# A change to a kernel

A Trainium2 kernel in Tile. Each change is traced through the code before it is run; then its result is given, and at the end why.

## The inputs

From the reference program:

~~~python
D_MODEL = 1024
BATCH = 1
SEQ = 256
DEPTH = 4
CTX_LEN = 256
GRID_W = 64
N_MIXERS = 3
N_SGU_LAYERS = (DEPTH + 2) // 3
N_RWKV_LAYERS = (DEPTH + 1) // 3
N_MLA_LAYERS = DEPTH // 3
RMS_EPS = 1e-6
SGU_WIDTH = 2 * D_MODEL
SGU_CHUNK = 128
SGU_GROUPS = 8
SGU_GROUP_W = SGU_WIDTH // SGU_GROUPS
RWKV_HEAD = 64
RWKV_WIDTH = D_MODEL
RWKV_HEADS = RWKV_WIDTH // RWKV_HEAD
RWKV_DECAY_LORA = 64
RWKV_ICLR_LORA = 64
RWKV_LN_EPS = 64e-5
RWKV_N_LERP = 6
MLA_HEADS = 16
MLA_NOPE = 128
MLA_ROPE = 64
MLA_QK_DIM = MLA_NOPE + MLA_ROPE
MLA_VDIM = 128
MLA_Q_RANK = 768
MLA_KV_RANK = 256
MLA_WIDTH = MLA_HEADS * MLA_VDIM
MLA_QBLOCK = 128
MLA_SCALE = MLA_QK_DIM ** -0.5
ROPE_BASE = 10000.0
ROPE_FREQS_PER_AXIS = MLA_ROPE // 4
kernel_name = 'hybrid_sgu_rwkv7_mla_dit_trunk'
~~~

The reference program's inputs, by name, type and shape:

~~~text
x: float32 [1, 256, 1024]
c: float32 [1, 1024]
ctx: float32 [1, 256, 1024]
c_ctx: float32 [1024]
ada_w: float32 [4, 1024, 3072]
ada_b: float32 [4, 3072]
sgu_w_in: float32 [2, 1024, 6144]
sgu_gain: float32 [2, 2048]
sgu_w_s: float32 [2, 8, 128, 128]
sgu_b_s: float32 [2, 8, 128]
sgu_w_out: float32 [2, 2048, 1024]
rwkv_mu: float32 [1, 6, 1024]
rwkv_w_in: float32 [1, 4, 1024, 1024]
rwkv_w_lora1: float32 [1, 2, 1024, 64]
rwkv_w_lora2: float32 [1, 2, 64, 1024]
rwkv_w0: float32 [1, 2, 1024]
rwkv_a_lora1: float32 [1, 2, 1024, 64]
rwkv_a_lora2: float32 [1, 2, 64, 1024]
rwkv_a0: float32 [1, 2, 1024]
rwkv_k_k: float32 [1, 1024]
rwkv_k_a: float32 [1, 1024]
rwkv_r_k: float32 [1, 16, 64]
rwkv_ln_gain: float32 [1, 1024]
rwkv_ln_bias: float32 [1, 1024]
rwkv_w_out: float32 [1, 1024, 1024]
mla_w_in: float32 [1, 1024, 3136]
mla_q_norm: float32 [1, 768]
mla_kv_norm: float32 [1, 256]
mla_w_uq: float32 [1, 768, 3072]
mla_w_ukv: float32 [1, 256, 4096]
mla_qk_gain_q: float32 [1, 192]
mla_qk_gain_k: float32 [1, 192]
mla_w_out: float32 [1, 2048, 1024]
~~~

## The kernel

This version passes the check below. Parts that the changes do not touch are left out, as marked.

~~~python
from contextlib import ExitStack
from itertools import chain as chained, islice
import numpy as np
import concourse.bass as bass
import concourse.tile as tile
from concourse import mybir
F32 = mybir.dt.float32
F32R = mybir.dt.float32r
AF = mybir.ActivationFunctionType
ALU = mybir.AluOpType
AX = mybir.AxisListType
PSUM = bass.MemoryType.PSUM
D = 1024
KD = 8
T = 512
RMS_EPS = 1e-6
def fm_tiles(w, kb, ob):
    n = w.shape[1] // (ob * 128)
    return np.ascontiguousarray(w.reshape(kb, 128, n, ob * 128).transpose(2, 1, 0, 3).reshape(n, 128, kb * ob * 128))
def tm_tiles(w, kc, nc=512):
    k, n = w.shape
    t = w.reshape(k // (128 * kc), kc, 128, n // nc, nc).transpose(3, 0, 2, 1, 4)
    return np.ascontiguousarray(t.reshape(-1, 128, kc * nc))
def cols(v):
    return v.reshape(-1, 128).T
def layout(inp):
# ... lines 27 to 29 left out
    o["xT"] = np.concatenate([a["ctx"][0], a["x"][0]], 0).T.reshape(KD, 128, T).transpose(1, 0, 2)
    o["cond"] = np.stack([cols(a["c_ctx"]), cols(a["c"][0])], -1)
    o["ada_w0"] = a["ada_w"][0].reshape(KD, 128, 6, 512).transpose(2, 1, 0, 3).reshape(6, 128, KD * 512)
    o["ada_wT"] = a["ada_w"][1:4].transpose(0, 2, 1).reshape(3, 12, 2, 128, D).transpose(0, 1, 3, 2, 4).reshape(3, 12, 128, 2 * D)
    o["condr"] = np.stack([a["c_ctx"], a["c"][0]])[None]
    o["ada_b"] = np.stack([cols(a["ada_b"][i]) for i in range(4)], 1)
    for j in range(2):
        w = a["sgu_w_in"][j]
# ... lines 38 to 48 left out
    for nm in "wa":
        o[f"rw_{nm}1"] = fm_tiles(a[f"rwkv_{nm}_lora1"][0].transpose(1, 0, 2).reshape(D, 128), 8, 1)
        o[f"rw_{nm}2"] = np.tile(a[f"rwkv_{nm}_lora2"][0].transpose(1, 0, 2), (2, 1, 1))
    o["rw_vec"] = np.stack([cols(a["rwkv_mu"][0, c]) for c in range(6)]
                           + [cols(a["rwkv_w0"][0, n]) for n in range(2)] + [cols(a["rwkv_a0"][0, n]) for n in range(2)]
                           + [cols(a["rwkv_" + nm][0]) for nm in ("k_k", "k_a", "r_k", "ln_gain", "ln_bias")], 1)
    t64 = np.arange(64)
    strict, incl = (t64[:, None] < t64[None, :]).astype(f), (t64[:, None] <= t64[None, :]).astype(f)
    o["masks"] = np.tile(np.concatenate([strict, incl], 1), (2, 1))
# ... lines 58 to 72 left out
    o["ml_vec"] = np.concatenate([cols(a["mla_q_norm"][0]), cols(a["mla_kv_norm"][0])]
                                 + [np.stack([g[0:128], np.tile(g[128:192], 2)], 1) for g in (gq, gk)], 1)
# ... lines 75 to 77 left out
    o["rope"] = np.stack([np.tile(fn(ang).astype(f).T, (4, 1)) for fn in (np.cos, np.sin)], 1)
# ... lines 79 to 85 left out
def body(tc, I, out):
    nc = tc.nc
    ctx = ExitStack()
    const = ctx.enter_context(tc.tile_pool(name="const", bufs=1))
    V, S, PE = nc.vector, nc.scalar, nc.tensor
    def ps(name, tag=None):
        tag = tag or env["ps"][0][0]
        return env["pp"].tile([128, 512], F32, tag=tag, name=name, bufs=dict(env["ps"])[tag])
    def pool(stack, name, **kw):
        return stack.enter_context(tc.tile_pool(name=name, bufs=1, reuse_waits="tile", **kw))
    def act_set(name):
        tc.keep_in_program_order(S.preload_act_table_set(name))
    def interleave(*flows):
        flows = [[0, *(f if isinstance(f, tuple) and len(f) else (f, 1000))] for f in flows]
        flows = [[d, iter(f), n] for d, f, n in flows]
        while flows:
            f = min(flows, key=lambda x: x[0] / x[2])
            f[0] += 1
            if next(f[1], flows) is flows:
                flows.remove(f)
    env = {}
    def at(name, dtype=F32, shape=(128, 512)):
        if shape[1] <= 256 and env["nb"]:
            return env["a"].tile(list(shape), dtype, tag="b", name=name, bufs=env["nb"])
        return env["a"].tile(list(shape), dtype, tag="a", name=name, bufs=env["na"])
    def small(name, shape, dtype=F32):
        return const.tile(list(shape), dtype, name=name)
    class phase:
        def __init__(self, name, na, npair, raw=3, nb=0, psum=(("ps", 8),), wn=2048, hi=2):
            self.name = name
            self.set = {"na": na, "npair": npair, "raw": raw, "nb": nb, "ps": psum, "wn": wn, "hi": hi}
        def __enter__(self):
            self.stack = ExitStack()
            env.update(self.set)
            env["w"] = pool(self.stack, "w" + self.name)
            env["a"] = pool(self.stack, "a" + self.name)
            env["pp"] = pool(self.stack, "p" + self.name, space=PSUM)
        def __exit__(self, *e):
            self.stack.close()
    def load(name, src, shape):
        t = const.tile(list(shape), F32, name=name)
        nc.sync.dma_start(out=t, in_=src)
        return t
    cond = load("cond", I["cond"], [128, KD, 2])
    xT = const.tile([128, KD, T], F32, name="xT")
    for k in range(KD):
        nc.sync.dma_start(out=xT[:, k, :], in_=I["xT"][:, k, :])
    ident = load("ident", I["ident"], [128, 128])
    sel2 = load("sel2", I["sel2"], [128, 2])
    ada_b = load("ada_b", I["ada_b"], [128, 4, 24])
    ones = const.tile([128, 128], F32, name="ones")
    nc.gpsimd.memset(ones, 1.0)
    eps = const.tile([128, 1], F32, name="eps")
    nc.gpsimd.memset(eps, RMS_EPS)
    def wload(src, n=None):
        return next(wparts(src, n))
    def wparts(src, n=None, parts=1):
        wp, size = env["w"], env["wn"]
        n = n or size
        raw = wp.tile([128, size], F32, tag="raw", name="raw", bufs=env["raw"])
        nc.sync.dma_start(out=raw[:, :n], in_=src)
        hi = wp.tile([128, size], F32R, tag="hi", name="hi", bufs=env["hi"])
        lo = wp.tile([128, size], F32R, tag="lo", name="lo", bufs=env["hi"])
        for i in range(0, n, n // parts):
            sl = slice(i, i + n // parts)
            S.copy(hi[:, sl], raw[:, sl])
            (nc.gpsimd if parts > 1 and i else V).tensor_tensor(lo[:, sl], raw[:, sl], hi[:, sl], ALU.subtract)
            if parts > 1:
                yield hi, lo
        yield hi, lo
    def silu_cond():
        scp = env["a"].tile([128, KD, 32], F32, tag="scp", name="scp")
        nc.gpsimd.memset(scp, 0.0)
        th = small("th", [128, KD, 2])
        S.activation(th, cond, AF.Tanh, scale=0.5)
        V.scalar_tensor_tensor(out=th, in0=th, scalar=1.0, in1=cond, op0=ALU.add, op1=ALU.mult)
        V.tensor_scalar(scp[:, :, 0:2], th, 0.5, None, ALU.mult)
        return scp
    mods = [const.tile([128, 24, 2], F32, name=f"mod{i}") for i in range(4)]
    def ada_load(chunks):
        raws = {}
        for n in chunks:
            for q in range(4):
                raws[n, q] = env["a"].tile([128, 2, T], F32, tag="p", name="adaw", bufs=env["npair"])
                nc.sync.dma_start(out=raws[n, q].rearrange("p k c -> p (k c)"), in_=I["ada_w0"][n, :, q * 1024:q * 1024 + 1024])
        return raws
    def ada_first(chunks, raws):
        pt = ps("adaT")
        for n in chunks:
            pm = ps("adap")
            for h in range(2):
                for kk in range(4):
                    k = h * 4 + kk
                    PE.matmul(pm[32 * kk:32 * kk + 32, :], scp[:, k, :], raws[n, k // 2][:, k % 2, :],
                              start=(h == 0), stop=(h == 1), tile_position=(0, 32 * kk))
            m4 = at("m4")
            S.copy(m4, pm)
            yield
            for q in range(4):
                f = n * 4 + q
                PE.matmul(pt[:, 2 * f:2 * f + 2], m4[:, q * 128:(q + 1) * 128], sel2, start=True, stop=True)
            f = slice(n * 4, n * 4 + 4)
            for c in range(2):
                V.tensor_tensor(mods[0][:, f, c], pt[:, 0:48].rearrange("p (f c) -> p f c", c=2)[:, f, c], ada_b[:, 0, f], ALU.add)
            if n in (2, 3):
                V.tensor_scalar(mods[0][:, f, :], mods[0][:, f, :], 1.0, None, ALU.add)
    def ada_rest():
        with ExitStack() as stack:
            p = pool(stack, "ada")
            scb = p.tile([128, 2, D], F32, name="scb")
            t = p.tile([128, 2, D], F32, tag="raw", name="t", bufs=2)
            nc.sync.dma_start(out=scb, in_=I["condr"].to_broadcast([128, 2, D]))
            S.activation(t, scb, AF.Tanh, scale=0.5)
            V.scalar_tensor_tensor(out=t, in0=t, scalar=1.0, in1=scb, op0=ALU.add, op1=ALU.mult)
            V.tensor_scalar(scb, t, 0.5, None, ALU.mult)
            junk = p.tile([128, D], F32, name="junk")
            for i in range(1, 4):
                m = mods[i]
                for t in range(12):
                    raw = p.tile([128, 2, D], F32, tag="raw", name="adaw", bufs=2)
                    nc.sync.dma_start(out=raw, in_=I["ada_wT"][i - 1, t].rearrange("p (f k) -> p f k", f=2))
                    for f in range(2):
                        for c in range(2):
                            if c or (i < 3 and (i < 2 or t < 8)):
                                V.scalar_tensor_tensor(out=junk, in0=raw[:, f, :], scalar=1.0, in1=scb[:, c, :], op0=ALU.mult,
                                                       op1=ALU.mult, accum_out=m[:, t * 2 + f, c:c + 1])
                    yield
                for c in range(2):
                    n = 24 if c or i < 2 else 16 if i < 3 else 0
                    if n:
                        V.tensor_tensor(m[:, 0:n, c], m[:, 0:n, c], ada_b[:, i, 0:n], ALU.add)
                        V.tensor_scalar(m[:, 8:16, c], m[:, 8:16, c], 1.0, None, ALU.add)
    accp = pool(ctx, "acc")
    state = {"acc": accp.tile([128, T], F32, name="acc"), "sq": lambda: at("h")}
    def sq_add(k, t0, t1=T, q=slice(0, 4)):
        cut = lambda t: t[:, t0:t1] if q == slice(0, 4) else t[:, t0:t1].rearrange("p (q t) -> p q t", q=4)[:, q]
        acc, x = cut(state["acc"]), cut(xT[:, k, :])
        if k == 0:
            S.activation(acc, x, AF.Square)
        else:
            sq = cut(state["sq"]())
            S.activation(sq, x, AF.Square)
            V.tensor_tensor(acc, acc, sq, ALU.add)
    def segs(t0):
        return [(c, max(t0, 256 * c), 256 * c + 256) for c in range(2) if 256 * c + 256 > t0]
    def rsqrt_bc(dst, src, scale, bias):
        S.activation(dst, src, AF.Ln, scale=scale, bias=bias)
        return S.activation(dst, dst, AF.Exp, scale=-0.5)
    def norm_rstd(t0, r=None):
        p = ps("ssq")
        PE.matmul(p[:, t0:T], ones, state["acc"][:, t0:T], start=True, stop=True)
        r = at("rstd") if r is None else r
        rsqrt_bc(r[:, t0:T], p[:, t0:T], 1.0 / D, eps)
        return r
    def seg_rstd(c):
        p, cs = ps("ssq"), slice(c * 256, c * 256 + 256)
        PE.matmul(p[:, cs], ones, state["acc"][:, cs], start=True, stop=True)
        rsqrt_bc(state["acc"][:, cs], p[:, cs], 1.0 / D, eps)
    def norm_mod(m, t0, hs, r, ks):
        for k in ks:
            h = at("h")
            V.tensor_tensor(h[:, t0:T], xT[:, k, t0:T], r[:, t0:T], ALU.mult)
            for c, a, b in segs(t0):
                if c:
                    V.tensor_scalar(h[:, a:b], h[:, a:b], m[:, 8 + k, c:c + 1], m[:, k, c:c + 1], ALU.mult, ALU.add)
                else:
                    S.activation(h[:, a:b], h[:, a:b], AF.Identity, scale=m[:, 8 + k, c:c + 1], bias=m[:, k, c:c + 1])
            split(h[:, t0:T], hs[k][:, :, t0:T])
    def pair(name, n=T):
        return env["a"].tile([128, 2, n], F32R, tag="p" if n == T else "a", name=name, bufs=env["npair"] if n == T else env["na"])
    def split(src, x):
        S.copy(x[:, 0], src)
        V.tensor_tensor(x[:, 1], src, x[:, 0], ALU.subtract)
    def mm3(p, whi, wlo, x, start, stop):
        if x.shape[2] == 256:
            PE.matmul(p, whi, x, start=start, stop=False)
            PE.matmul(p[:, 0:256], wlo, x[:, 0], start=False, stop=stop)
        else:
            PE.matmul(p, whi, x[:, 0], start=start, stop=False)
            PE.matmul(p, whi, x[:, 1], start=False, stop=False)
            PE.matmul(p, wlo, x[:, 0], start=False, stop=stop)
    def both(p, n, name="pb"):
        t = at(name, shape=(128, n))
        S.copy(t, p[:, 0:n])
        if n == 256:
            V.tensor_tensor(t, t, p[:, 256:512], ALU.add)
        return t
    def out_proj(src, sT, m, t0, sq=True, done=None, ob=2, seam=None):
        for o in range(4 if seam else KD):
            p = ps("op")
            if o % ob == 0:
                hi, lo = wload(src[o // ob])
            for k in range(8):
                sl = slice((k * ob + o % ob) * 128, (k * ob + o % ob + 1) * 128)
                mm3(p, hi[:, sl], lo[:, sl], sT[k], k == 0, k == 7)
            if t0:
                for c in range(2):
                    V.scalar_tensor_tensor(out=xT[:, o, t0:T], in0=p[:, c * 256:c * 256 + 256], scalar=m[:, 16 + o, 1:2],
                                           in1=xT[:, o, t0:T], op0=ALU.mult, op1=ALU.add)
            else:
                for c, a, b in segs(t0):
                    V.scalar_tensor_tensor(out=xT[:, o, a:b], in0=p[:, a:b], scalar=m[:, 16 + o, c:c + 1],
                                           in1=xT[:, o, a:b], op0=ALU.mult, op1=ALU.add)
            if sq:
                sq_add(o, t0)
            if done:
                done(o)
            yield
        if seam:
            ws = [wload(src[o]) for o in (2, 3)]
            for c in range(2):
                cs = slice(c * 256, c * 256 + 256)
                for o in range(4, KD):
                    p = ps("op")
                    hi, lo = ws[o // 2 - 2]
                    for k in range(8):
                        sl = slice((k * ob + o % ob) * 128, (k * ob + o % ob + 1) * 128)
                        PE.matmul(p[:, 0:256], hi[:, sl], sT[k][:, 0, cs], start=k == 0, stop=False)
                        PE.matmul(p[:, 0:256], hi[:, sl], sT[k][:, 1, cs], start=False, stop=False)
                        PE.matmul(p[:, 0:256], lo[:, sl], sT[k][:, 0, cs], start=False, stop=k == 7)
                    V.scalar_tensor_tensor(out=xT[:, o, cs], in0=p[:, 0:256], scalar=m[:, 16 + o, c:c + 1], in1=xT[:, o, cs],
                                           op0=ALU.mult, op1=ALU.add)
                    sq_add(o, cs.start, cs.stop)
                    if (c, o) == (1, 4):
                        seam(0)
                    yield
    def sgu(j, m, t0, done=None, first=None, early=None, later=(), head=None):
        later = iter(later)
        n = T - t0
        tbs = list(range(t0 // 128, 4))
        r = norm_rstd(t0)
        head = head or wload(I[f"sgu_v{j}"][0])
        if first:
            first()
        hs = [pair("hp") for _ in range(KD)]
        norm_mod(m, t0, hs, r, range(4 if early else 8))
        ss = const.tile([128, 4, 4], F32, tag="ss", name="ss")
        v = {}
        for c in range(4):
            if c == 3:
                next(later, None)
            pv = {tb: ps("pv") for tb in tbs}
            for half in range(2):
                if early and (c, half) == (0, 1):
                    early()
                    norm_mod(m, t0, hs, r, range(4, 8))
                whi, wlo = wload(I[f"sgu_v{j}"][c * 2 + half]) if c + half else head
                for kk in range(4):
                    k = half * 4 + kk
                    for tb in tbs:
                        sl = slice(tb * 128, tb * 128 + 128)
                        ws_ = slice(kk * 512, kk * 512 + 512)
                        PE.matmul(pv[tb], hs[k][:, 0, sl], whi[:, ws_], start=k == 0, stop=False)
                        PE.matmul(pv[tb], hs[k][:, 0, sl], wlo[:, ws_], start=False, stop=False)
                        PE.matmul(pv[tb], hs[k][:, 1, sl], whi[:, ws_], start=False, stop=k == 7)
            for tb in tbs:
                if tb % 2 == 0:
                    v2 = env["a"].tile([128, 2, T], F32, tag="p", name="v", bufs=env["npair"])
                v[c, tb] = v2[:, tb % 2, :]
                S.activation(v[c, tb], pv[tb], AF.Gelu_apprx_tanh)
                sq = at("vsq")
                S.activation(sq, v[c, tb], AF.Square, accum_out=ss[:, tb, c:c + 1])
        gain = load(f"sgu_gain{j}", I[f"sgu_gain{j}"], [128, 16])
        ws = env["a"].tile([128, 8, 128], F32, tag="ws", name="ws")
        nc.sync.dma_start(out=ws, in_=I[f"sgu_ws{j}"])
        bs = env["a"].tile([128, 8, 128], F32, tag="bs", name="bs")
        nc.sync.dma_start(out=bs, in_=I[f"sgu_bs{j}"])
        gh = const.tile([128, 16], F32, name=f"gh{j}")
        V.tensor_scalar(gh, gain, 0.5, None, ALU.mult)
        bh = bs
        V.tensor_scalar(bh, bs, 0.5, None, ALU.mult)
        next(later, None)
        rs = const.tile([128, 4], F32, tag="rs", name="rs")
        V.tensor_reduce(out=rs[:, t0 // 128:], in_=ss[:, t0 // 128:, :], op=ALU.add, axis=AX.X)
        rsqrt_bc(rs[:, t0 // 128:], rs[:, t0 // 128:], 1.0 / 2048, eps)
        for c in range(4):
            for tb in tbs:
                V.tensor_scalar(v[c, tb], v[c, tb], rs[:, tb:tb + 1], None, ALU.mult)
        sT = []
        nb = n // 128
        for g in range(8):
            pu, pz = [], []
            for nm, dst in (("u", pu), ("z", pz)):
                whi, wlo = wload(I[f"sgu_{nm}{j}"][g])
                for b in range(2):
                    p = ps("p" + nm)
                    for k in range(KD):
                        sl = slice(k * 256 + b * 128, k * 256 + b * 128 + 128)
                        mm3(p, whi[:, sl], wlo[:, sl], hs[k][:, :, t0:T], k == 0, k == 7)
                    dst.append(both(p, 256, nm) if n == 256 else p)
                    next(later, None)
                if g == 4 and nm == "u":
                    interleave(op)
            for b in range(2):
                pm = ps("pm")
                for i, tb in enumerate(tbs):
                    d0 = g * 256 + b * 128
                    PE.matmul(pm[:, i * 128:(i + 1) * 128], v[d0 // 512, tb][:, d0 % 512:d0 % 512 + 128], ws[:, g, :],
                              start=True, stop=True)
                q = g * 2 + b
                tz, gu, mx = at("tz", shape=(128, n)), at("gu", shape=(128, n)), at("mx", shape=(128, n))
                S.activation(tz, pz[b], AF.Tanh, scale=0.5)
                V.scalar_tensor_tensor(out=tz, in0=tz, scalar=1.0, in1=pz[b], op0=ALU.add, op1=ALU.mult)
                S.activation(gu, pu[b], AF.Gelu_apprx_tanh)
                V.tensor_tensor(gu, gu, tz, ALU.mult)
                V.scalar_tensor_tensor(out=mx.rearrange("p (c q) -> p c q", c=nb),
                                       in0=pm[:, 0:n].rearrange("p (c q) -> p c q", c=nb), scalar=gh[:, q:q + 1],
                                       in1=bh[:, g, None, :].to_broadcast([128, nb, 128]), op0=ALU.mult, op1=ALU.add)
                V.tensor_tensor(mx, mx, gu, ALU.mult)
                s = pair("s", n)
                split(mx, s)
                sT.append(s)
            if g % 4 == 3:
                last = g == 7
                if last and j == 0:
                    act_set("natural_log_exp_and_others")
                op = out_proj(I[f"sgu_o{j}"][4 * (g // 4):4 * (g // 4) + 4], sT, m, t0, sq=last and j == 0, done=done if last else None, seam=seg_rstd if last and j == 0 else None)
                sT = []
                if last:
                    interleave(op)
    KAPPA2 = 0.5 * float(np.exp(-0.5))
    H = [slice(0, 64), slice(64, 128)]
    def rwkv(m):
        vec = load("rw_vec", I["rw_vec"], [128, 15, 8])
        masks = load("masks", I["masks"], [128, 128])
        bd = load("bd", I["bd"], [128, 128])
        bdm = const.tile([128, 128], F32, name="bdm")
        V.tensor_scalar(bdm, bd, 1.0 / 64, None, ALU.mult)
        half = const.tile([128, 5, 8], F32, name="half")
        V.tensor_scalar(half[:, 0:4, :], vec[:, 6:10, :], 0.5, None, ALU.mult)
        V.tensor_scalar(half[:, 4, :], vec[:, 11, :], 0.5, None, ALU.mult)
        hvec = const.tile([128, 3, 8], F32, name="hvec")
        V.tensor_scalar(hvec, vec[:, 12:15, :], 0.5, None, ALU.mult)
        kab = const.tile([128, 8], F32, name="kab")
        V.tensor_scalar(kab, half[:, 4, :], -1.0, 1.0, ALU.mult, ALU.add)
        eps12 = const.tile([128, 1], F32, name="eps12")
        nc.gpsimd.memset(eps12, 1e-12)
        epsln = const.tile([128, 1], F32, name="epsln")
        nc.gpsimd.memset(epsln, 64e-5)
        lstack = ExitStack()
        dp = lstack.enter_context(tc.tile_pool(name="dram", bufs=1, space=bass.MemoryType.DRAM))
        spill = {}
        vt = [dp.tile([T, D], F32, name=f"vt{n}") for n in range(2)]
        xz = dp.tile([128, KD, T], F32, name="xz")
        vstack, hstack = ExitStack(), ExitStack()
        xp = pool(vstack, "xv", side="right")
        xv = xp.tile([128, KD, T], F32, name="xv")
        wl = xp.tile([128, T], F32, name="wl")
        al = xp.tile([128, T], F32, name="al")
        omk = const.tile([128, 8], F32, name="omk")
        V.tensor_scalar(omk, vec[:, 1, :], -1.0, 1.0, ALU.mult, ALU.add)
        hmk = const.tile([128, 8], F32, name="hmk")
        V.tensor_scalar(hmk, vec[:, 1, :], 0.5, None, ALU.mult)
        with phase("1", 5, 12, 2):
            hx = pool(hstack, "hx", side="right")
            hp, xx = [], []
            parts = [wparts(I["rw_k"][i], None, 8) for i in range(2)]
            head = {}
            rstd, ks = state["acc"], []
            def keyed(c):
                cs = slice(c * 256, c * 256 + 256)
                for k in range(KD):
                    if c == 0:
                        head.update(enumerate([next(p) for p in parts]))
                        hp.append(hx.tile([128, 2, 258], F32, tag="hp", name="hp", bufs=8))
                        nc.gpsimd.memset(hp[k][:, :, 0:258:257], 0.0)
                        xx.append(hx.tile([128, 2, 256], F32, tag="xx", name="xx", bufs=8))
                        ks.append(pair("xs"))
                    p, h, x = hp[k], hp[k][:, c, 1:257], xx[k][:, c]
                    V.tensor_tensor(h, xT[:, k, cs], rstd[:, cs], ALU.mult)
                    S.activation(h, h, AF.Identity, scale=m[:, 8 + k, c:c + 1], bias=m[:, k, c:c + 1])
                    nc.gpsimd.tensor_tensor(x, p[:, c, 0:256], p[:, c, 2:258], ALU.add)
                    t = at("xs")[:, 0:256]
                    S.activation(t, h, AF.Identity, scale=omk[:, k:k + 1])
                    V.scalar_tensor_tensor(out=t, in0=x, scalar=hmk[:, k:k + 1], in1=t, op0=ALU.mult, op1=ALU.add)
                    split(t, ks[k][:, :, cs])
            def centered():
                for k in range(KD):
                    V.scalar_tensor_tensor(out=xx[k], in0=xx[k], scalar=0.5, in1=hp[k][:, :, 1:257], op0=ALU.mult, op1=ALU.subtract)
            def lerp1(c, k, t):
                V.scalar_tensor_tensor(out=t.rearrange("p (c t) -> p c t", c=2), in0=xx[k], scalar=vec[:, c, k:k + 1],
                                       in1=hp[k][:, :, 1:257], op0=ALU.mult, op1=ALU.add)
                return t
            def lerp(c):
                res = []
                for k in range(KD):
                    x = pair("xs")
                    split(lerp1(c, k, at("xs")), x)
                    res.append(x)
                return res
            late = []
            def proj(src, ob, n, xs, evac, lag=0, first=1, head={}, seam=None):
                o = 0
                while o < n:
                    os = range(o, o + (first if o == 0 else 1))
                    w, pp = {}, {}
                    for o in os:
                        if o % ob == 0:
                            w[o // ob] = hi, lo = head.get(o // ob) or wload(src[o // ob], 1024 * ob)
                        w[o // ob] = hi, lo
                        pp[o] = ps("pj")
                    for c in range(2 if seam and o < first else 0):
                        cs = slice(c * 256, c * 256 + 256)
                        for k in range(KD):
                            if (c, k) == (0, 2):
                                seam()
                            for o in os:
                                sl = slice((k * ob + o % ob) * 128, (k * ob + o % ob + 1) * 128)
                                hi, lo = w[o // ob]
                                PE.matmul(pp[o][:, cs], hi[:, sl], xs[k][:, 0, cs], start=k == 0, stop=False)
                                PE.matmul(pp[o][:, cs], hi[:, sl], xs[k][:, 1, cs], start=False, stop=False)
                                PE.matmul(pp[o][:, cs], lo[:, sl], xs[k][:, 0, cs], start=False, stop=k == KD - 1)
                    for k in range(0 if seam and o < first else KD):
                        for o in os:
# ... lines 500 to 510 left out
            def low(nm, c, fn, dst):
                hi, lo = wload(I[f"rw_{nm}1"][0], 1024)
                p = ps("plo")
                for k in range(KD):
                    x = pair("xs")
                    split(lerp1(c, k, at("xs")), x)
                    mm3(p, hi[:, k * 128:k * 128 + 128], lo[:, k * 128:k * 128 + 128], x, k == 0, k == KD - 1)
                    yield
                S.activation(dst, p, fn)
                yield
            def mixes():
                for k in range(KD):
                    lerp1(2, k, xv[:, k, :])
                    yield
                for k in range(KD):
                    nc.sync.dma_start(out=xz[:, k, :], in_=lerp1(3, k, at("xs")))
                    yield
            def keep(nm):
                def f(o, p):
                    t = hx.tile([128, T], F32, tag="ev", name="ev", bufs=3)
                    S.copy(t, p)
                    spill[nm, o] = dp.tile([128, T], F32, name=f"{nm}{o}")
                    nc.scalar.dma_start(out=spill[nm, o], in_=t)
                    if nm == "k":
                        kk, sq = hx.tile([128, T], F32, tag="kk", name="kk", bufs=6), hx.tile([128, T], F32, tag="kk", name="kksq", bufs=6)
                        V.tensor_scalar(kk, p, vec[:, 10, o:o + 1], None, ALU.mult)
                        S.activation(sq, kk, AF.Square)
                        def normalize():
                            q = ps("kks")
                            PE.matmul(q, bd, sq, start=True, stop=True)
                            rsqrt_bc(sq, q, 1.0, eps12)
                            V.tensor_tensor(kk, kk, sq, ALU.mult)
                            spill["kk", o] = dp.tile([128, T], F32, name=f"kk{o}")
                            nc.sync.dma_start(out=spill["kk", o], in_=kk)
                        late.append(normalize)
                return f
            def second():
                seg_rstd(1)
                keyed(1)
                centered()
            keyed(0)
            interleave(proj(I["rw_k"], 2, 8, ks, keep("k"), 1, 4, head, second))
            interleave((proj(I["rw_r"], 2, 8, lerp(0), keep("r")), 8),
                       (chained(low("w", 4, AF.Tanh, wl), low("a", 5, AF.Copy, al), mixes()), 34))
            hstack.close()
        sstack = ExitStack()
        sp = pool(sstack, "scan")
        env["ps"] = (("f", 1), ("n", 1), ("s", 2), ("c", 4))
        env["pp"] = pool(sstack, "pscan", space=PSUM)
        def st(tag, shape, bufs, dtype=F32):
            return sp.tile(list(shape), dtype, tag=tag, name=tag, bufs=bufs)
        def ct(tag, shape, bufs, dtype=F32):
            return cp.tile(list(shape), dtype, tag=tag, name=tag, bufs=bufs)
# ... lines 564 to 580 left out
        def rev(t, n):
            v = t.rearrange("p (s t) -> p s t", s=2)
            return v[:, :, ::-1] if n else v
        def seg(t):
            return t.rearrange("p (s t) -> p s t", s=2)
        two = lambda t: t.rearrange("p r t -> p (r t)")
        NF = 7
        def features(g, f):
            f["12"] = st("12", [128, 4, 8], 3)
            for pr in range(2):
                o = g * 2 + pr
                w2 = {}
                for nm in "wa":
                    raw = st("f", [128, T], NF)[:, 0:256].rearrange("p (n c) -> p n c", n=2)
                    nc.sync.dma_start(out=raw, in_=I[f"rw_{nm}2"][:, :, o * 128:o * 128 + 128])
                    whi, wlo = st("w2" + nm, [128, 2, 128], 1, F32R), st("l2" + nm, [128, 128], 1, F32R)
                    S.copy(whi, raw)
                    for n in range(2):
                        V.tensor_tensor(wlo[H[n]], raw[H[n], n], whi[H[n], n], ALU.subtract)
                    w2[nm] = whi, wlo
                def second(p, nm, n):
                    PE.matmul(p, w2[nm][0][:, n], lora[nm][:, n], start=True, stop=False)
                    PE.matmul(p, w2[nm][1][H[n]], lora[nm][H[n], n], start=False, stop=True)
                def fetch(nm, tag="f", n=NF):
                    t = st(tag, [128, T], n)
                    nc.sync.dma_start(out=t, in_=spill[nm, o])
                    return t
                ko, ro, kk = fetch("k"), fetch("r"), fetch("kk")
                kd = []
                for n in range(2):
# ... lines 611 to 624 left out
                    P = Pt[n]
# ... lines 626 to 628 left out
                    yield
                    def r4(x):
                        return rev(x, n).rearrange("p s (c t) -> p s c t", c=4)
                    for sg in range(2):
                        ar = st(f"AR{sg}", [128, 4, 2, 64], 8)
                        V.tensor_tensor(ar[:, :, 0, :], r4(kk)[:, sg], P[:, sg * 4:sg * 4 + 4, 0:64], ALU.mult)
                        V.tensor_tensor(ar[:, :, 1, :], r4(ro)[:, sg], P[:, sg * 4:sg * 4 + 4, 1:65], ALU.mult)
                        f["AR"][lane, sg] = ar
                    yield
# ... lines 638 to 653 left out
                if pr == 0:
                    spill["rk", g] = dp.tile([128, 2, T], F32, name=f"rk{g}")
                nc.sync.dma_start(out=spill["rk", g][:, pr], in_=kd[0])
                yield
        def inverse(f):
            X = f["X"] = st("X", [128, 32, 64], 2)
            for lane in range(4):
                pn = ps("nab", "n")
                for i in range(8):
                    for hf in range(2):
                        for h in range(2):
                            bk, ar = f["BK"][lane, i // 4], f["AR"][lane, i // 4]
                            PE.matmul(pn[64 * h + 32 * hf:64 * h + 32 * hf + 32, i * 64:i * 64 + 64 - 32 * hf],
                                      bk[H[h], 2 * (i % 4) + 1, 32 * hf:32 * hf + 32], ar[H[h], i % 4, 0, 32 * hf:64], start=True, stop=True)
                p8 = pn.rearrange("p (i t) -> p i t", i=8)
                S.copy(X[:, lane * 8:lane * 8 + 8, 0:32], p8[:, :, 0:32])
# ... lines 670 to 695 left out
            GT = st("Tm", [128, 32, 32], 1)
            for b in range(2):
                pg = ps("pg", "n")
                for uu in range(16):
                    u = b * 16 + uu
                    for h in range(2):
                        q = 64 * h
                        PE.matmul(pg[q + 32:q + 64, uu * 32:uu * 32 + 32], X[q:q + 32, u, 32:64], T11[q:q + 32, u, :],
                                  start=True, stop=True, tile_position=(q, q + 32))
                for h in range(2):
                    q = 64 * h + 32
# ... lines 707 to 709 left out
                for uu in range(16):
                    u = b * 16 + uu
                    for h in range(2):
                        q = 64 * h
                        PE.matmul(px[q:q + 32, uu * 32:uu * 32 + 32], GT[q + 32:q + 64, u, :], X[q + 32:q + 64, u, 32:64],
                                  start=True, stop=True, tile_position=(q + 32, q))
                for h in range(2):
                    q = 64 * h
                    S.copy(X[q:q + 32, b * 16:b * 16 + 16, 32:64], px[q:q + 32, :].rearrange("p (u s) -> p u s", u=16))
                yield
        def stacked(bk, h, i):
            j = 2 * (i % 4) + h
            return bk[H[h], j:j + 2, :].rearrange("p a s -> p (a s)")
# ... lines 723 to 760 left out
        def chain(g, f):
            X = f["X"]
            s0 = None
            nxt = f["first"]
            LH = [(l, h) for l in range(4) for h in range(2)]
            for i in range(8):
# ... lines 767 to 783 left out
                Z = ct("Z", [128, 4, 64], 1)
# ... lines 785 to 792 left out
                py = q4(ps("py", "c"))
# ... lines 794 to 851 left out
        def bonus(g, c, b):
            ts = slice(c * 256, c * 256 + 256)
            v = ct("fin", [128, 2, 256], 3)
            nc.sync.dma_start(out=b, in_=spill["rk", g][:, :, ts])
            nc.sync.dma_start(out=v, in_=spill["v", g][:, :, ts])
            pb = ps("bon", "f" if g == 3 else "c")
            PE.matmul(pb, bd, two(b), start=True, stop=True)
            V.tensor_tensor(two(b), pb, two(v), ALU.mult)
            for pr in range(2):
                o = g * 2 + pr
                S.activation(b[:, pr], b[:, pr], AF.Identity, bias=hvec[:, 2, o:o + 1])
            yield
        ALL = slice(0, 4)
        def quarters(q):
            if q == ALL:
                return lambda t: t, lambda p: p.rearrange("p (r t) -> p r t", r=2)
            return (lambda t: t.rearrange("p r (q t) -> p r q t", q=4)[:, :, q],
                    lambda p: p[:, 0:256].rearrange("p (r q t) -> p r q t", r=2, q=2))
# ... lines 870 to 892 left out
        def wout(g, oo, w):
            nc.sync.dma_start(out=w.rearrange("p k o c -> p (k o c)"), in_=I["rw_o"][oo, :, g * 512:g * 512 + 512])
            return w
# ... lines 896 to 913 left out
        flip = vw.tile([128, 128], F32, tag="flip", name="flip", bufs=1)
        V.tensor_copy(flip, ident[:, ::-1])
        def wv(i):
            w = vw.tile([128, 4, T], F32, tag="w", name="wv", bufs=3)
            nc.sync.dma_start(out=w.rearrange("p k c -> p (k c)"), in_=I["rw_v"][i])
            return w
        wvs = [wv(i) for i in range(2)]
        def values():
            for c in range(2):
                ws = [wvs.pop(0) if wvs else wv(c * 2 + hf) for hf in range(2)]
                vs = []
                for tb in range(4):
# ... lines 926 to 928 left out
                    v = vw.tile([128, T], F32, tag="v", name="v", bufs=8)
# ... lines 930 to 934 left out
                    vr = vw.tile([128, T], F32, tag="vr", name="vr", bufs=2)
# ... lines 936 to 943 left out
                for oo in range(4):
# ... lines 945 to 948 left out
                    t = vw.tile([128, T], F32, tag="v", name="v", bufs=8)
                    S.copy(t, p)
                    if o % 2 == 0:
                        spill["v", o // 2] = dp.tile([128, 2, T], F32, name=f"v{o // 2}")
# ... lines 953 to 962 left out
        for g in range(4):
# ... lines 964 to 968 left out
            for c in range(2):
# ... lines 970 to 973 left out
                if (g, c) == (3, 0):
                    last, late = last[:1], last[1]
                interleave((islice(ahead, 31 + 25 * c), 34), (islice(z, 8 if g == 3 else 4), 5 * (1 + (g == 3))), (islice(steps, 16), 16), (chained(*last), 8))
                last = normed(g, f, c), added(g, f, c, "cccc")
        wz = [ct("wz", [128, 4, 256], 2) for _ in range(2)]
        b = wz[0][:, 0:2]
        ws = [wout(3, oo, t.rearrange("p a (b c) -> p a b c", b=2)) for oo, t in enumerate((wz[0][:, 2:4], wz[1][:, 0:2], wz[1][:, 2:4], ct("z", [128, 2, 256], 3)))]
        op30 = added(3, f, 0, "cscc", ws=ws)
        interleave((islice(steps, 12), 12), (chained(late, normed(3, f, 0), bonus(3, 1, b)), 11))
        interleave((steps, 4), (normed(3, f, 1, b, slice(1, 3)), 4), (islice(op30, 1), 2))
        interleave((normed(3, f, 1, b, slice(0, 4, 3)), 3), (chained(op30, added(3, f, 1, "sscc", slice(1, 3), ws)), 7))
        interleave(added(3, f, 1, "sfcn", slice(0, 4, 3), ws))
        cstack.close()
        sstack.close()
        lstack.close()
    def mla(m):
        with phase("2", 0, 0, 4, psum=(("pA", 4), ("pB", 4)), wn=1024, hi=3):
            ep = env["a"]
            def tl(tag, shape, bufs, dtype=F32):
                return ep.tile(list(shape), dtype, tag=tag, name=tag, bufs=bufs)
# ... lines 994 to 1004 left out
            X = slice(256, 512)
# ... lines 1006 to 1008 left out
            for c, a, b in segs(0)[::-1]:
                for k in range(KD):
                    h = tl("t1", q256, 4)
                    V.tensor_tensor(h, xT[:, k, a:b], r[:, a:b], ALU.mult)
                    x = hs[c][k] = tl("hx" if c else "s", [128, 2, 256], 8 if c else 16, F32R)
                    if k % 2:
                        S.activation(h, h, AF.Identity, scale=m[:, 8 + k, c:c + 1], bias=m[:, k, c:c + 1])
                        split(h, x)
                    else:
                        S.activation(x[:, 0], h, AF.Identity, scale=m[:, 8 + k, c:c + 1], bias=m[:, k, c:c + 1])
                        V.tensor_scalar(h, h, m[:, 8 + k, c:c + 1], m[:, k, c:c + 1], ALU.mult, ALU.add)
                        V.tensor_tensor(x[:, 1], h, x[:, 0], ALU.subtract)
            hx = hs[1]
            def mm256(w, xs, dst):
                p = ps("fm", "pA")
                for k, x in enumerate(xs):
                    sl = slice(k * 128, k * 128 + 128)
                    mm3(p, w[0][:, sl], w[1][:, sl], x, k == 0, k == len(xs) - 1)
                S.copy(dst, p[:, 0:256])
                V.tensor_tensor(dst, dst, p[:, 256:512], ALU.add)
            def latent(blocks, g0, width, n, res):
# ... lines 1030 to 1037 left out
                p = ps("lss", "pB")
                PE.matmul(p[:, 0:n], ones, acc, start=True, stop=True)
                r = tl("e", [128, T], 4)[:, 0:n]
                rsqrt_bc(r, p[:, 0:n], 1.0 / width, eps)
# ... lines 1042 to 1047 left out
            def gates():
                for t in range(16):
                    w = wload(I["ml_z"][t])
                    z = tl("z", q256, 16)
                    mm256(w, hx, z)
                    e = tl("t1", q256, 4)
                    S.activation(e, z, AF.Abs)
# ... lines 1055 to 1062 left out
            for t in range(6):
                with tc.issue_after(state["act"].ins), tc.issue_after(state["dve"].ins):
                    w = wload(I["ml_cq"][t])
                if t % 2 == 0:
                    cv = tl("v", [128, 2, 256], 4)
                cqr.append(cv[:, t % 2])
                mm256(w, hx, cqr[-1])
            ckvr = []
            for o in range(2):
# ... lines 1072 to 1079 left out
            def rotate(dst, src):
                p = ps("sw", "pA")
                PE.matmul(p[:, 0:256], swap, src, start=True, stop=True)
                t = tl("t1", q256, 4)
                V.tensor_tensor(t, p[:, 0:256], rope[:, 1], ALU.mult)
                V.tensor_tensor(dst, src, rope[:, 0], ALU.mult)
                V.tensor_tensor(dst, dst, t, ALU.add)
            def project(g, d):
                w = wload(I["ml_kv"][g])
                d["kn"] = []
                kt = lambda: tl("hx" if g else "s", [128, T], 8 if g else 16)
                d["krh"], d["v"] = kt(), []
                def keys(hh):
                    p = ps("kn", "pA")
                    for k in range(2):
                        sl = slice(k * 256 + hh * 128, k * 256 + hh * 128 + 128)
                        mm3(p, w[0][:, sl], w[1][:, sl], ckv[k], k == 0, k == 1)
                    t = kt()
                    S.copy(t, p)
                    sq = tl("lt", [128, T], 4)
                    S.activation(sq, t, AF.Square)
                    V.tensor_tensor(sq[0:64], sq[0:64], krs, ALU.add)
                    d["kn"].append(t)
                    return sq
                def scaled(hh, sq):
                    p = ps("kss", "pA")
                    PE.matmul(p, ones, sq, start=True, stop=True)
                    hf = slice(64 * hh, 64 * hh + 64)
                    r = tl("lt", [128, T], 4)
                    rsqrt_bc(r, p, 1.0 / 192, eps)
                    t = d["kn"][hh]
                    V.scalar_tensor_tensor(out=t, in0=t, scalar=vec[:, 10:11], in1=r, op0=ALU.mult, op1=ALU.mult)
                    V.tensor_tensor(d["krh"][hf], krg[hf], r[hf], ALU.mult)
                def values(tb):
                    p = ps("pv", "pA")
                    t = tl("v", [128, 2, 256], 4)
                    for b in range(2):
                        pp_ = p[:, b * 256:b * 256 + 256]
                        for k in range(2):
                            sl, ws = slice((tb + b) * 128, (tb + b) * 128 + 128), slice(512 + k * 256, 768 + k * 256)
                            PE.matmul(pp_, ckv[k][:, 0, sl], w[0][:, ws], start=k == 0, stop=False)
                            PE.matmul(pp_, ckv[k][:, 0, sl], w[1][:, ws], start=False, stop=False)
                            PE.matmul(pp_, ckv[k][:, 1, sl], w[0][:, ws], start=False, stop=k == 1)
                        d["v"].append(t[:, b])
                    S.copy(t.rearrange("p a b -> p (a b)"), p)
# ... lines 1125 to 1143 left out
                def queries(hh):
                    hf = slice(64 * hh, 64 * hh + 64)
                    t = tl("qn", q256, 4)
                    mm256(wload(I["ml_qn"][g * 2 + hh], 768), cq, t)
                    sq = tl("t1", q256, 4)
                    S.activation(sq, t, AF.Square)
                    V.tensor_tensor(sq[hf], sq[hf], qrs[hf], ALU.add)
                    S.activation(t, t, AF.Identity, scale=vec[:, 8:9])
                    d["qn"].append(t)
                    return sq
                def norms(hh, sq):
                    pq = ps("qss", "pA")
                    for qb in range(2):
                        PE.matmul(pq[:, qb:qb + 1], sq[:, qb * 128:qb * 128 + 128], ones[:, 0:1], start=True, stop=True)
                    rh = rq[:, hh * 2:hh * 2 + 2]
                    S.activation(rh, pq[:, 0:2], AF.Ln, scale=1.0 / 192, bias=eps)
                    S.activation(rh, rh, AF.Exp, scale=-0.5, bias=lsc)
# ... lines 1161 to 1188 left out
            def attend(g, d, before):
                rq = d["rq"]
                for hh in range(2):
                    hf = slice(64 * hh, 64 * hh + 64)
                    pt = []
                    for qb in range(2):
                        qs = slice(qb * 128, qb * 128 + 128)
                        j = hh * 2 + qb
                        p = ps("sc", "pB")
                        PE.matmul(p, d["qn"][hh][:, qs], d["kn"][hh], start=True, stop=False)
                        PE.matmul(p[:, 0:256], d["qo"][hf, qs], d["krh"][hf, 0:256], start=False, stop=False)
                        PE.matmul(p[:, 256:512], d["qr"][hf, qs], d["krh"][hf, 256:512], start=False, stop=True)
                        sm = tl("sm", [128, 4], 4)
                        V.tensor_reduce(out=sm[:, 0:1], in_=p, op=ALU.max, axis=AX.X)
# ... lines 1203 to 1209 left out
                        if qb == 0:
                            prev = before.pop()
                            for _ in range(2):
                                next(prev, None)
                                yield
                    yield from prev
                    before.append(weighted(d, hh, g * 2 + hh, pt))
            cq = [tl("cq", [128, 2, 256], 6, F32R) for _ in range(6)]
# ... lines 1218 to 1220 left out
            def latents():
                yield from latent(ckvr, 6, 256, T, ckv)
                S.activation(krs, kr[0:64], AF.Square)
                S.activation(krg, kr, AF.Identity, scale=vec[:, 11:12])
                krr = tl("t1", q256, 4)
                rotate(krr, krg[:, X])
                V.tensor_copy(krg[:, X], krr)
                yield
                yield from latent(cqr, 0, 768, 256, cq)
            nxt = {}
            before = [iter(())]
            interleave((gates(), 16), (chained(latents(), project(0, nxt)), 22))
            for g in range(8):
                cur, nxt = nxt, {}
                if g == 5:
                    first = out_proj(I["ml_o"][0:8], sT[0:8], m, 256, sq=False, ob=1)
                flows = [(attend(g, cur, before), 10), (project(g + 1, nxt), 12) if g < 7 else ()]
                flows.reverse()
                if g >= 5:
                    flows.append((islice(first, 3), 3))
                interleave(*flows)
            interleave(before.pop())
            interleave(out_proj(I["ml_o"][8:16], sT[8:16], m, 256, ob=1))
    def store(o):
        nc.sync.dma_start(out=out[:, o, :], in_=xT[:, o, T - out.shape[2]:T])
    with phase("0", 4, 20, 3):
        scp = silu_cond()
        for k in range(KD):
            sq_add(k, 0)
        act_set("natural_log_exp_and_others")
        raws = ada_load((0,))
        head0 = wload(I["sgu_v0"][0])
        raws.update(ada_load((2,)))
        def first():
            interleave(ada_first((0, 2), raws))
            raws.update(ada_load((1, 3)))
        def later():
            r4 = ada_load((4,))
            yield
            yield from ada_first((4,), r4)
            r5 = ada_load((5,))
            yield
            yield
            yield from ada_first((5,), r5)
        sgu(0, mods[0], 0, first=first, early=lambda: interleave(ada_first((1, 3), raws)), later=later(), head=head0)
        for _ in ada_rest():
            pass
    rwkv(mods[1])
    mla(mods[2])
    with phase("3", 20, 12, 3, hi=3):
        sgu(1, mods[3], 256, done=store)
    ctx.close()
def kernel(**inputs):
    import concourse.bacc as _bacc
    from concourse.bass_utils import run_bass_kernel_spmd as _run
    nc = _bacc.Bacc("TRN2", target_bir_lowering=False, num_devices=1, dynamic_dma_scratch_size=1024)
    arrays, aps = {}, {}
    for name, a in layout(inputs).items():
        arrays[f"in_{name}"] = a
        aps[name] = nc.dram_tensor(f"in_{name}", a.shape, mybir.dt.from_np(a.dtype), kind="ExternalInput").ap()
    o = nc.dram_tensor("out_0", (128, KD, 256), F32, kind="ExternalOutput").ap()
    with tile.TileContext(nc) as tc:
        body(tc, aps, o)
    r = _run(nc, [arrays], core_ids=[0])
    got = r.results[0]["out_0"]
    return np.ascontiguousarray(got.transpose(1, 0, 2).reshape(D, 256).T)[None]
~~~

## The check

Each version is built for the chip and then run in the instruction-level simulator with its race detector on. The run must end, and the outputs must be finite and agree with the reference within bounds. A version can fail by a data race, a semaphore race, a deadlock, NaN or inf, wrong values, a read of memory that it has not written, or a refusal by the build. The simulator fills memory that was never written with NaN and refuses most reads of bytes that still belong to an earlier tile. Tile gives a tile its slot at its first write; tiles of one tag take their slots in the order in which the code first writes them, while other ready work may be reordered; a deadlock over slots is found when the kernel is built. The race detector takes semaphore waits and drains, with what follows from them, as order. Queue order serves between TensorE's matmuls and transposes, except in the row-tile case below; on another engine it does not order a compute instruction's write after an earlier compute instruction's read, whatever the distance. It also counts as data races, when nothing orders them, two engines on one PSUM bank and 32-partition quadrant, reads included; two matmuls from different row tiles of one tiling mode into one bank and quadrant; and two Pool instructions in which different Q7 cores both read or both write the same 16 partitions, the cores being counted from each operand's start partition. A wait on an engine's compute instruction covers its earlier compute instructions. Most reads of SBUF or PSUM bytes last written under another tensor's name are refused, padding included.

## Change 1, to the kernel above

~~~diff
--- before.py
+++ after.py
@@ -111,13 +111,17 @@
     def small(name, shape, dtype=F32):
         return const.tile(list(shape), dtype, name=name)
     class phase:
-        def __init__(self, name, na, npair, raw=3, nb=0, psum=(("ps", 8),), wn=2048, hi=2):
-            self.name = name
+        def __init__(self, name, na, npair, raw=3, nb=0, psum=(("ps", 8),), wn=2048, hi=2, apart=False):
+            self.name, self.apart = name, apart
             self.set = {"na": na, "npair": npair, "raw": raw, "nb": nb, "ps": psum, "wn": wn, "hi": hi}
         def __enter__(self):
             self.stack = ExitStack()
             env.update(self.set)
-            env["w"] = pool(self.stack, "w" + self.name)
+            env["w"] = env["wh"] = pool(self.stack, "w" + self.name)
+            env["s"] = None
+            if self.apart:
+                env["s"] = pool(self.stack, "s" + self.name, side="right")
+                env["wh"] = pool(self.stack, "h" + self.name, side="right")
             env["a"] = pool(self.stack, "a" + self.name)
             env["pp"] = pool(self.stack, "p" + self.name, space=PSUM)
         def __exit__(self, *e):
@@ -144,8 +148,8 @@
         n = n or size
         raw = wp.tile([128, size], F32, tag="raw", name="raw", bufs=env["raw"])
         nc.sync.dma_start(out=raw[:, :n], in_=src)
-        hi = wp.tile([128, size], F32R, tag="hi", name="hi", bufs=env["hi"])
-        lo = wp.tile([128, size], F32R, tag="lo", name="lo", bufs=env["hi"])
+        hi = env["wh"].tile([128, size], F32R, tag="hi", name="hi", bufs=env["hi"])
+        lo = env["wh"].tile([128, size], F32R, tag="lo", name="lo", bufs=env["hi"])
         for i in range(0, n, n // parts):
             sl = slice(i, i + n // parts)
             S.copy(hi[:, sl], raw[:, sl])
@@ -392,7 +396,7 @@
                                        in0=pm[:, 0:n].rearrange("p (c q) -> p c q", c=nb), scalar=gh[:, q:q + 1],
                                        in1=bh[:, g, None, :].to_broadcast([128, nb, 128]), op0=ALU.mult, op1=ALU.add)
                 V.tensor_tensor(mx, mx, gu, ALU.mult)
-                s = pair("s", n)
+                s = env["s"].tile([128, 2, n], F32R, tag="s", name="s", bufs=8) if env["s"] else pair("s", n)
                 split(mx, s)
                 sT.append(s)
             if g % 4 == 3:
@@ -437,7 +441,7 @@
         hmk = const.tile([128, 8], F32, name="hmk")
         V.tensor_scalar(hmk, vec[:, 1, :], 0.5, None, ALU.mult)
         with phase("1", 5, 12, 2):
-            hx = pool(hstack, "hx", side="right")
+            hx = pool(hstack, "hx")
             hp, xx = [], []
             parts = [wparts(I["rw_k"][i], None, 8) for i in range(2)]
             head = {}
@@ -1243,7 +1247,7 @@
             interleave(out_proj(I["ml_o"][8:16], sT[8:16], m, 256, ob=1))
     def store(o):
         nc.sync.dma_start(out=out[:, o, :], in_=xT[:, o, T - out.shape[2]:T])
-    with phase("0", 4, 20, 3):
+    with phase("0", 4, 16, 3, apart=True):
         scp = silu_cond()
         for k in range(KD):
             sq_add(k, 0)
~~~

### Trace

1. The hunks, in order.
   - `phase.__init__` gains `apart`. `__enter__` sets `env["wh"]` and `env["s"]`, and with `apart` it opens pools "s0" and "h0" on the right side.
   - `wparts` takes `hi`/`lo` from `env["wh"]` (tags "hi" and "lo", `env["hi"]` slots each).
   - `sgu` takes `s` from `env["s"]` (tag "s", 8 slots) when that pool exists, else from `pair("s", n)`.
   - Pool "hx" of phase 1 moves from the right side to the left.
   - Phase "0" goes from `npair` 20 to 16, with `apart=True`. Tag "p" of pool "a0" therefore has 16 slots.

2. Pool stacking. In phase 0 the left side holds "w0" then "a0", and the right side holds "s0" then "h0". The ExitStack closes p, a, h, s, w, which is last-in-first-out on each side. `ada_rest` opens "ada" on the left above "a0" and closes it inside the phase. Pool "xv" opens on the right only after phase 0 has closed. Nothing is out of order.

3. Phases 1, 2 and 3. `env["wh"] = env["w"] = pool(...)` and `env["s"] = None` run on every entry, so no pool of phase 0 leaks. In phase 3, n = 256 and `env["s"]` is None, so `pair` gives tag "a" as before. The moved "hx" opens above "a1" and is closed by `hstack.close()` before the phase ends, again last-in-first-out.

4. Does `s` keep shape and dtype? In phase 0, n = 512. `pair("s", 512)` was `[128, 2, 512]` F32R and the new tile is the same. `split` writes both halves before `mm3` reads them. Each group of `out_proj` reads eight `s` tiles. The second eight begin at g = 4 after `interleave(op)` has traced the first group's reads, so 8 slots serve.

5. Space in phase 0, in bytes per partition.
   - "w0": raw 3 × 8192 = 24576.
   - "h0": hi and lo 2 × 2 × 8192 = 32768.
   - "s0": 8 × 4096 = 32768.
   - "a0": 4 × 2048 + 16 × 4096 + scp 1024 + ws 4096 + bs 4096 = 82944.
   - "ada": scb 8192 + raw 16384 + junk 4096 = 28672.
   - "acc": 2048.
   - Printed const tiles: about 21400, of which xT is 16384.

   The sum is about 225200 bytes, or 219.9 KiB. The Trainium skill gives 224 KiB active, less a descriptor scratch that is normally 16 KiB. The code sets `dynamic_dma_scratch_size=1024`, which would leave 223 KiB if that is the whole carveout. Const tiles in left-out lines are unseen, so a fit is likely but the total cannot be closed exactly.

6. Tag "p" in phase 0: who takes slots, in the order of first writes? `ada_load((0,))` takes 4 and `ada_load((2,))` takes 4. `first` then adds `ada_load((1, 3))`, 8 more, for 16 of 16. `norm_mod(..., range(4))` writes hs 0 to 3, which take slots of chunks 0 and 2. The matmuls of `ada_first((0, 2), raws)`, traced earlier, release those. After `early`, hs 4 to 7 fit as well. At c = 0 the tag holds hs 8, and chunks 1 and 3 have been released.

7. The v tiles. `if tb % 2 == 0` makes two v2 tiles per c, so c = 0, 1, 2 bring 6 and the tag holds 14. At c = 3, `next(later, None)` (first call) writes r4, 4 tiles, before the v2 tiles of c = 3. Two slots are free, so q0 and q1 load while q2 and q3 stand waiting.

8. Does r4 block for ever? The second `next` traces `ada_first((4,), r4)`. With h = 0, k runs 0 to 3 and reads `raws[n, k // 2]`, which is q0 and q1 only. These matmuls need one "ps" slot behind the four `pv` of c = 3. The 8 "ps" slots hold those five once the GELUs of c = 2 have read their banks. They can be scheduled ahead of the stalled GELUs of c = 3. Their end frees q0 and q1, q2 and q3 load, h = 1 runs, all four are released, and v2 of c = 3 gets its two slots. Evacuating `pm` into `m4` waits behind `vsq` in tag "a", but holding that bank stalls nothing here. This place is tight, but closes.

9. State after c = 3: hs 8 plus v 8 = 16 of 16. The hs tiles are read by `mm3` for u and z up to g = 7, so none is released early. The v2 tiles of c = 0 are read by `PE.matmul(pm[...], v[d0 // 512, tb]...)` with d0 = g*256 + b*128. Index 0 covers g = 0 and 1, so their last read is at g = 1, b = 1.

10. Where does r5 fall? The third `next` is in g = 0, u, b = 0: it finishes `ada_first((4,))` and traces `r5 = ada_load((5,))`, four more "p" tiles. The fourth call (u, b = 1) moves to the second bare `yield`. The fifth (z, b = 0) enters `ada_first((5,), r5)` and traces `pm = ps("adap")` with its matmuls. The sixth (z, b = 1) traces the `pt` part.

11. Can r5 q0 get a slot? It needs the 17th, and the first "p" tiles to be released after step 9 are v2 of c = 0. They need the `pm = ps("pm")` matmuls of g = 0 and g = 1, both b.

12. Can those matmuls be moved ahead of `ada_first((5,))`? In phase 0 every `ps(...)` uses the one tag "ps" with 8 slots, and tiles of a tag are first written in code order. The order is: pu b0, [pt of chunk 4], pu b1, pz b0, "adap" of chunk 5, pz b1, [pt of chunk 5], then "pm" of g = 0. So "pm" of g = 0 cannot have its first write before "adap" of chunk 5 has had its own. That first write is the matmul with k = 0, which reads `raws[5, 0]`.

13. The cycle: r5 q0 waits for a "p" slot from v2 of c = 0. That release waits for "pm" of g = 0 and g = 1. "pm" waits in tag "ps" behind "adap" of chunk 5, which waits for r5 q0. No schedule breaks it. With 20 slots the count was 8 + 8 + 4 = 20, exactly enough. The move of `s` to its own pool freed slots only for later g, while r5 still needs four beside hs and v.

14. Remaining places. `wparts` gives V or Pool the same operands as before, only from another pool. The DRAM pool and phase 1 counts are unchanged. No new PSUM sharing appears.

15. Weighing. The cycle of step 13 follows from printed counts and holds on every schedule; the build should report it while allocating slots. A refusal for space (step 5) is the lesser possibility, given about 3 KiB of margin under an assumed limit. The forecast is a deadlock over tag "p" of phase 0.

Verdict before the run: it deadlocks (chance of passing: 4 in 100).

### Result

The version deadlocked.

~~~text
DeadlockException: Deadlock detected!
Tile adaw_887 (needed by I-888, InstDMACopy from kernel.py::174) is waiting for a slot of tag 'p' of pool 'a0' (bufs=16); all of that tag's slots are held by hp_210, hp_211, hp_212, hp_213, hp_214, hp_215, hp_216, hp_217, v_409, v_416, v_535, v_542, v_661, v_668, v_795, v_802.
Tile hi_1086 (needed by I-1088, InstTensorCopy from kernel.py::155) is waiting for a slot of tag 'hi' (without tag= or offset=, a tile's tag is its name) of pool 'h0' (bufs=2); all of that tag's slots are held by hi_1030, hi_922.
Tile raw_1320 (needed by I-1321, InstDMACopy from kernel.py::150) is waiting for a slot of tag 'raw' (without tag= or offset=, a tile's tag is its name) of pool 'w0' (bufs=3); all of that tag's slots are held by raw_1084, raw_1174, raw_1230.
If the tiles on a line above must be live at the same time, raise bufs= for their tag or give some of them another tag.
  line 1286, in kernel: with tile.TileContext(nc) as tc:
~~~

## Trying a fix

Step 13 found it: `adaw_887` is r5 q0, and the 16 slots of tag 'p' in pool 'a0' are held by `hp_210` to `hp_217` and `v_409` to `v_802`. r5 needs four slots elsewhere; tag "s" of "s0" has them before the first `s`.

~~~diff
--- before.py
+++ after.py
@@ -167,9 +167,9 @@
         return scp
     mods = [const.tile([128, 24, 2], F32, name=f"mod{i}") for i in range(4)]
-    def ada_load(chunks):
+    def ada_load(chunks, src=None, tag="p", bufs=None):
         raws = {}
         for n in chunks:
             for q in range(4):
-                raws[n, q] = env["a"].tile([128, 2, T], F32, tag="p", name="adaw", bufs=env["npair"])
+                raws[n, q] = (src or env["a"]).tile([128, 2, T], F32, tag=tag, name="adaw", bufs=bufs or env["npair"])
                 nc.sync.dma_start(out=raws[n, q].rearrange("p k c -> p (k c)"), in_=I["ada_w0"][n, :, q * 1024:q * 1024 + 1024])
         return raws
@@ -1263,5 +1263,5 @@
             yield
             yield from ada_first((4,), r4)
-            r5 = ada_load((5,))
+            r5 = ada_load((5,), env["s"], "s", 8)
             yield
             yield
~~~

r5 takes four of eight empty "s" slots, and its matmuls free them before `s` 4 to 7 need them, so "adap" of chunk 5 no longer waits for "pm". Tag "p" then ends at 8 + 8 = 16. Slot size stays 4096 bytes and no space is added. The remaining risk is the margin of about 3 KiB in phase 0, with unseen const tiles, and an unseen fault of the moved "hx"; both seem smaller than the cure. Chance of passing: 85 in 100.

The patched version passed the check.

The run confirms that r5 in tag "s" of "s0" removes the deadlock, that phase 0 fits and that the moved "hx" passes with the rest; the patched version was not run on a chip. The patch cures the fault for the check. It gives up "s0" as a pool for `s` alone: the fifth `s` waits for r5's reads. r4 still loads through tag "p" with two slots free; moving it the same way was not tried.

## Why change 1 failed

The rule that decides is the check's own: tiles of one tag are first written in code order. A load therefore closes a cycle when the reads that would free its slot need a tile that stands, in another tag, behind the load's consumer. The message names no PSUM tile; that link comes from the code. In the passing kernel 20 slots covered 8 + 8 + 4.

On a chip. The build stops while the instructions are being ordered, so no program exists and nothing reaches a chip.

The trace in hindsight. The forecast was right and by the real cause: steps 9 to 13 decided it.

One false phrase: step 13, "freed slots only for later g". `s` is taken in every g from g = 0 on; it gave no relief because it is first written after r5.

The message bears out the conclusion of step 8: `v_795` and `v_802`, the v2 tiles of c = 3, hold slots, so r4 did not block. The patched version keeps the pools and their sizes as the change set them, so the space doubt of step 5, about 3 KiB of margin, is settled as a fit.

To carry over. When a change lowers the slot count of a tag or adds live tiles to it, count the live tiles at each first write into the tag. Where no slot is free, check whether the reads that would free one are queued, in some tag's first-write order, behind work that needs the waiting tile.
